# A change to a kernel

A Trainium2 kernel in raw Bass. Each change is traced through the code before it is run; then its result is given, and at the end why.

## The inputs

From the reference program:

~~~python
D_MODEL = 1024
BATCH = 1
SEQ = 256
DEPTH = 2
CHUNK = 64
Q_BLOCK = 128
A_HEADS = 8
A_HEAD_DIM = 64
A_WIDTH = A_HEADS * A_HEAD_DIM
IDX_HEADS = 8
IDX_DIM = 64
TOPK_MAX = 256
B_HEADS = 8
B_Q_LORA = 384
B_KV_LORA = 256
B_NOPE = 64
B_ROPE = 32
B_QK = B_NOPE + B_ROPE
B_V = 64
B_WIDTH = B_HEADS * B_V
ROPE_BASE = 10000.0
REL_BUCKETS = 32
REL_MAX_DIST = 128
D_FF = 2816
CONV_W = 3
EPS = 1e-6
IN_SIZES = (A_WIDTH, A_WIDTH, A_WIDTH,
            IDX_HEADS * IDX_DIM, IDX_DIM, IDX_HEADS,
            B_Q_LORA, B_KV_LORA, B_ROPE,
            D_MODEL, D_MODEL)
IN_COLS = 3 * A_WIDTH + IDX_HEADS * IDX_DIM + IDX_DIM + IDX_HEADS + B_Q_LORA + B_KV_LORA + B_ROPE + 2 * D_MODEL
DEPTH_2 = 1
CTX_LEN = 256
GRID_W = 64
H_A = 4
DK_A = 128
DV_A = 128
C_A = H_A * DV_A
SHORT_CONV = 5
H_B = 8
N_B = 64
C_B = H_B * N_B
LORA_W = 64
LORA_A = 64
LORA_G = 128
A_COLS = 4 * C_A + 4 * H_A
B_COLS = 3 * C_B + 2 * LORA_W + 2 * LORA_A + LORA_G
N_GROUPS = 4
EXPERTS_PER_GROUP = 8
def setup_inputs(seed=0):
    out = dict(first_inputs(seed))
    for name, value in second_inputs(seed + 1).items():
        if name != "x":
            out[name + "_2"] = value
    return out
def setup_inputs(seed=0):
    import zlib
    import numpy as np
    out = dict(_drawn_inputs(seed))
    spreads = {}
    factors = {'rel_bias': 2.832,
     'a_q_norm': 8.0,
     'a_k_norm': 6.389,
     'b_cq_norm': 8.0,
     'b_ckv_norm': 7.262,
     'b_q_norm': 8.0,
     'b_k_norm': 8.0,
     'b_gate': 8.0,
     'conv_b': 3.935,
     'c_ctx_2': 23.728,
     'ada_b_2': 6.837,
     'norm_mix_g_2': 5.797,
     'norm_ffn_g_2': 23.212,
     'gdn_a_log_2': 4.444,
     'gdn_onorm_g_2': 49.494,
     'rwkv_w2_2': 36.0,
     'rwkv_a0_2': 8.0,
     'rwkv_a2_2': 3.142,
     'rwkv_k_k_2': 53.176,
     'rwkv_k_a_2': 6.174,
     'rwkv_lnx_g_2': 64.0,
     'rwkv_lnx_b_2': 200.0,
     'router_grp_b_2': 200.0,
     'router_exp_b_2': 64.0,
     'ctx_2': 8.0,
     'rwkv_w0_2': 8.0}
    for name, (base, spread) in spreads.items():
        noise = np.random.default_rng([zlib.crc32(name.encode()), seed]).standard_normal(out[name].shape)
        drawn = base * np.exp(spread * noise) if base else spread * noise
        out[name] = __import__('jax').numpy.asarray(drawn.astype(out[name].dtype))
    for name, factor in factors.items():
        out[name] = (out[name] * factor).astype(out[name].dtype)
    return out
~~~

## The kernel

This version passes the check below. Parts that the changes do not touch are left out, as marked.

~~~python
import math
from contextlib import ExitStack
from itertools import chain, zip_longest
import concourse.bass as bass
import numpy as np
from concourse import mybir
ALU = mybir.AluOpType
ACT_F = mybir.ActivationFunctionType
AX = mybir.AxisListType.X
F32 = mybir.dt.float32
U8 = mybir.dt.uint8
P = 128
# ... lines 13 to 21 left out
ROPE = 32
# ... lines 23 to 35 left out
RH = 8
N_EXP = 32
CH = 64
# ... lines 39 to 56 left out
def offsets(parts):
    out, at = {}, 0
# ... lines 59 to 61 left out
    out["all"] = at
    return out
COL = offsets([(f"{n}{l}", w) for l in range(DEPTH) for n, w in (
    ("mix", KD), ("ffn", KD), ("aq", 1), ("ak", 1), ("cq", 3), ("ckv", 2), ("bq", 1), ("bk", 1),
    ("conv", 4 * 2 * FT))] + [("ada_b", 48), ("c", KD), ("cc", KD), ("mix2", KD), ("ffn2", KD), ("gconv", 60)])
ROW = offsets([("mu", B_COLS), ("w0", 1024), ("a0", 1024), ("k_k", 512), ("k_a", 512), ("r_k", 512),
               ("lnx_g", 512), ("lnx_b", 512), ("a_log", 8), ("dt", 8), ("onorm", 128), ("rb", 36), ("fin", D)])
K1 = offsets([("ident", P), ("cos", TT * 16), ("sin", TT * 16), ("hidden", TT * S), ("bucket", 2 * S - 1), ("flip", P)])
# ... lines 70 to 76 stand in the diff
def kept_row(n):
    return 4 * (n % 8) + 64 * (n // 8 % 2)
def constants():
    k1 = np.zeros((P, K1["all"]), np.float32)
    k1[:, K1["ident"]:K1["ident"] + P] = np.eye(P)
    k1[:, K1["flip"]:K1["flip"] + P] = np.eye(P)[::-1]
    half = ROPE // 2
    inv = np.float32(10000.0) ** (-np.arange(half, dtype=np.float32) / np.float32(half))
    ang = np.arange(S, dtype=np.float32)[:, None] * inv[None, :]
    for m in range(TT):
        k1[:, K1["cos"] + m * 16:K1["cos"] + m * 16 + 16] = np.cos(ang[m * P:(m + 1) * P])
        k1[:, K1["sin"] + m * 16:K1["sin"] + m * 16 + 16] = np.sin(ang[m * P:(m + 1) * P])
        tq = m * P + np.arange(P)
        ok = (np.arange(S)[None, :] // 64) <= (tq // 64)[:, None]
        k1[:, K1["hidden"] + m * S:K1["hidden"] + (m + 1) * S] = np.where(ok, 0.0, HIDDEN)
    rel = np.arange(-(S - 1), S)
# ... lines 93 to 96 left out
    k1[bucket, K1["bucket"] + np.arange(2 * S - 1)] = 1.0
    k2a = np.zeros((P, K2A["all"]), np.float32)
    k2 = np.zeros((P, K2["all"]), np.float32)
    s, t = np.arange(P)[:, None], np.arange(P)[None, :]
    i, j = np.arange(P)[:, None] % CH, np.arange(CH)[None, :]
    def put_a(name, a):
        k2a[:, K2A[name]:K2A[name] + a.shape[1]] = a
    def put(name, a):
        k2[:, K2[name]:K2[name] + a.shape[1]] = a
    put_a("shift", 0.5 * (np.abs(s - t) == 1) - 1.0 * (s == t))
    put_a("shift_n", 0.5 * ((s == 0) & (t == P - 1)))
    put_a("shift_p", 0.5 * ((s == P - 1) & (t == 0)))
    put("reset16", np.broadcast_to(1.0 * (np.arange(T2 * P) % 16 != 0), (P, T2 * P)))
    put("reset4", np.broadcast_to(1.0 * (np.arange(T2 * P // 16) % 4 != 0), (P, T2 * P // 16)))
    for d in range(2):
        before = (s < t) if d == 0 else (s > t)
# ... lines 113 to 116 left out
        put_a(f"cum{d}", 1.0 * incl - 1.0 * (early & same))
        put_a(f"cumx{d}", 1.0 * (before & same) - 1.0 * (early & same))
# ... lines 119 to 123 left out
        put_a(f"col3{d}", c3)
        near = (i < j) if d == 0 else (i > j)
        far = (i > j) if d == 0 else (i < j)
        put_a(f"strictT{d}", 1.0 * near)
        put_a(f"nstrictT{d}", -1.0 * near)
        put_a(f"inclT{d}", 1.0 * (near | (i == j)))
# ... lines 130 to 136 stand in the diff
    k3[:, K3["earlier"]:K3["earlier"] + P] = 1.0 * (s < t)
    k3[:, K3["iota"]:K3["iota"] + 512] = np.arange(512.0)
    k3[:, K3["slot"]:K3["slot"] + 1] = s
    k3[:, K3["skip"]:K3["skip"] + 8] = -1e6 * (s != kept_row(np.arange(8)))
    k3[:, K3["spare"]:K3["spare"] + 20] = np.where(s == kept_row(np.arange(20)), 2.0 * S + np.arange(20) % 16, 1e6)
    k3[:, K3["index"]:K3["index"] + 8] = np.arange(8.0)
    k3[:, K3["ones"]:K3["ones"] + P] = 1.0
    return k1, np.concatenate([k2a, k2, k3], 1)
# ... lines 145 to 152 left out
    def __init__(self, base, at=0):
        self.base, self.at = base, at
# ... lines 155 to 167 left out
def build(nc, stream, experts_in, experts_out, cols, rows, k1, k2, lora, x_in, ctx_in, rel_bias, out):
    sizes = slab_sizes()
    starts = np.concatenate([[0], np.cumsum(sizes)]).tolist()
    with ExitStack() as ctx:
# ... lines 172 to 178 left out
        cc = sb("columns", [P, COL["all"]])
# ... lines 180 to 211 left out
        def program(PE=None, DVE=None, ACT=None, POOL=None, SP=None):
# ... lines 213 to 262 left out
            def load_expert(g, mark=None):
# ... lines 264 to 266 left out
                full = expert_full[slot_of[g]] if w < N_EXP else extra_full[3 * ((w - N_EXP) // 2) + g % 3]
                slot = expert_slots[slot_of[g]]
                if w < N_EXP:
                    if SP:
                        if mark:
                            SP.wait_ge(done[mark[0]], mark[1])
                        if g % 3 < 2:
                            e = w + g % 3
                            SP.dma_start(slot, experts_in[P * e:P * e + P, :]).then_inc(full, 16)
                        else:
                            SP.dma_start(slot.rearrange("p (a b) -> p a b", a=2),
                                         experts_out[P * w:P * w + 2 * P, :].rearrange("(a p) b -> p a b", a=2))\
                                .then_inc(full, 16)
                elif POOL:
                    POOL.wait_ge(done[mark[0]], mark[1])
                    at = w - N_EXP
                    if g % 3 < 2:
                        row_ = bass.IndirectOffsetOnAxis(ap=rows_i[:, at + g % 3:at + g % 3 + 1], axis=0)
                        POOL.indirect_dma_start(out=slot, out_offset=None, in_=experts_in, in_offset=row_,
                                                bounds_check=N_EXP * P - 1, oob_is_err=False).then_inc(full, 16)
                    else:
                        for j in range(2):
                            row_ = bass.IndirectOffsetOnAxis(ap=rows_i[:, at + j:at + j + 1], axis=0)
                            POOL.indirect_dma_start(out=slot[:, 2 * D * j:2 * D * j + 2 * D], out_offset=None,
                                                    in_=experts_out, in_offset=row_,
                                                    bounds_check=N_EXP * P - 1, oob_is_err=False).then_inc(full, 16)
# ... lines 293 to 344 left out
            copy_act = lambda dst, src: nc.scalar.activation(dst, src, ACT_F.Copy)
            in_columns = lambda a: a.rearrange("p h n -> p (h n)")
            turn_blocks = lambda dst, src: nc.vector.transpose(in_columns(dst), in_columns(src))
            def pe_after(fn, *marks):
                if PE:
                    for who, n in marks:
                        PE.wait_ge(done[who], n)
                    fn().then_inc(pe_done, 1)
                c.pe += 1
                return "pe", c.pe
            def dve_after(fn, *marks):
                if DVE:
                    for who, n in marks:
                        DVE.wait_ge(done[who], n)
                    fn().then_inc(dve_done, 1)
                c.dve += 1
                return "dve", c.dve
            def act_after(fn, *marks):
                if ACT:
                    for who, n in marks:
                        ACT.wait_ge(done[who], n)
                    fn().then_inc(act_done, 1)
                c.act += 1
                return "act", c.act
            def pool_after(fn, *marks):
                if POOL:
                    for who, n in marks:
                        POOL.wait_ge(done[who], n)
                    fn().then_inc(pool_done, 1)
                c.pool += 1
                return "pool", c.pool
# ... lines 376 to 421 left out
            kc2 = get(3240)
# ... lines 423 to 437 left out
            def k2a(name, n=P, at=0):
                return kc2[:, K2A[name] + at:K2A[name] + at + n]
# ... lines 440 to 466 left out
            def modulation_products(j, b):
                g, part = divmod(j, 4)
# ... lines 469 to 505 left out
            def context_rows(mark):
                if SP:
                    SP.wait_ge(done[mark[0]], mark[1])
                    SP.dma_start(ctx_sb, ctx_in.rearrange("b (m p) d -> p (b m) d", p=P)).then_inc(ctx_full, 16)
                    SP.dma_start(kc2[:, 0:K2A["all"]], k2[:, 0:K2A["all"]]).then_inc(block2_full, 16)
# ... lines 511 to 1134 left out
            def project(T, s, w):
# ... lines 1136 to 1146 left out
                if b % 2:
                    part_mark[T, s] = out_act(b, lambda: copy_act(o, v), p)
                else:
                    part_mark[T, s] = out_dve(b, lambda: nc.vector.tensor_copy(o, v), p)
            def shift(s, seqs=(0, 1)):
                at = PARTS[s][0]
                for seq in seqs:
                    n = used_columns(s, seq)
                    both = []
                    for i in range(2):
# ... lines 1157 to 1159 left out
                        def products():
                            mm(bank[b][:, 0:n], k2a("shift"), bc[:, 2 * seq + i, at:at + n], start=True, stop=False)
                            return mm(bank[b][:, 0:n], k2a("shift_n" if i == 0 else "shift_p"),
# ... lines 1163 to 1205 left out
            chainmem = [get(4, RH, CH) for _ in range(2)]
# ... lines 1207 to 1211 left out
            rbs, rks, avs = [[get(RH, CH) for _ in range(2)] for _ in range(3)]
# ... lines 1213 to 1224 left out
            y = after_mu(TT, RH, CH)
            products_room = [pool_room, after_mu(512)]
            dcols = [[small(4, 3) for _ in range(2)] for _ in range(2)]
            bonus, bonus_add, rsk, stat = small(TT, RH), small(2, RH), small(T2, RH), small(4, RH)
# ... lines 1229 to 1244 left out
            for T in range(T2):
# ... lines 1246 to 1254 left out
                def low_out():
                    last = copy_act(flat(loT[:, T, :, :]), bank[b][:, 0:2 * P])
                    return copy_act(gT[:, T - 2, :], bank[b][:, 2 * P:3 * P]) if T >= 2 else last
# ... lines 1258 to 1271 left out
                    project(T, 2, w2)
                    if T == 3:
                        close_slab()
                    yield
                yield from shift(2)
            all4 = lambda a: a.unsqueeze(1).to_broadcast([P, 4, P])
# ... lines 1278 to 1283 stand in the diff
            def chain_unit(n, d):
                seq, step = divmod(n, 2)
                par, late = n % 2, seq == 1
                T = 2 * seq + (step if d == 0 else 1 - step)
                pr = pair[d]
                by_head = pr.rearrange("p g (i w n) -> p (g i) w n", i=4, w=2)
                by_chunk = pr.rearrange("p c (i w n) -> p c i w n", i=4, w=2)
                full = [pr[:, b, :].rearrange("p (h n) -> p h n", n=CH) for b in range(2)]
                X, Xt, Mt, Y, N0, Wt, U = Xs[d], Xts[d], Mts[d], Ys[d], N0s[d], Wts[d], Us[d]
                rb, rk, av, st, ak = rbs[d], rks[d], avs[d], states[d], Ys[d]
# ... lines 1294 to 1296 left out
                head_of = lambda q: 2 * (q % 4) + q // 4
                mask = lambda name: by8(k2a(f"{name}{d}", CH))
                ready, before = prepared[n, d], step_end.get((n - 1, d), (shifted[0], shifted[2]))
                first = 0 if d == 0 else 1
                def by_position(w, A, B):
                    for i in range(4):
                        for g, c_ in QUADS:
# ... lines 1304 to 1314 stand in the diff
                p = pe_after(key_products, *ready, *before)
                def key_masks():
                    last = tt(ak, by_head[:, :, 0, :], mask("strictT"), ALU.mult)
                    return tt(rk, by_head[:, :, 1, :], mask("inclT"), ALU.mult) if late else last
                m_keys = dve_after(key_masks, p)
                yield
                def turned_products():
                    last = by_position(0, bT, aT)
                    return by_position(1, bT, rT) if late else last
                p = pe_after(turned_products, m_keys)
                def turned_masks():
                    link(tt(Mt, by_head[:, :, 0, :], mask("nstrictT"), ALU.mult))
                    link(tt(Mt, Mt, by8(eye), ALU.add))
                    link(tt(Xt, Mt, mask("lv0T"), ALU.mult))
                    last = turn_blocks(X, Xt)
                    return tt(rb, by_head[:, :, 1, :], mask("inclT"), ALU.mult) if late else last
# ... lines 1331 to 1356 stand in the diff
                    for i in range(4):
                        for c_, g in QUADS:
                            q = 4 * g + i
                            last = mm(by_chunk[half[g], c_, i, 0, :], aa[half[c_], head_of(q), :], Xt[half[c_], q, :],
                                      start=True, stop=True)
                    return last
                p_wt = pe_after(keys_turned, m_xt)
                m_wt = act_after(lambda: copy_act(Wt, by_chunk[:, :, :, 0, :]), p_wt)
                yield
                moved = pr[:, 1, :].rearrange("p (w i n) -> p w i n", w=2, i=4)[:, 0, :, :]
                def state_values(c_):
                    for i in range(4):
                        for g in range(2):
                            h = 2 * i + g
                            last = mm(moved[half[g], i, :], kd[half[c_], h, :], v[half[c_], h, :], start=(i == 0), stop=False)
                    return last
                def values():
                    for q in range(RH):
                        for c_ in range(2):
                            mm(full[0][half[c_], q, :], Xt[half[c_], q, :], av[half[c_], head_of(q), :],
# ... lines 1377 to 1380 left out
                for c_ in (first, 1 - first):
                    hc = half[c_]
                    def correct(g):
                        for i in range(4):
                            last = mm(full[0][hc, 4 * g + i, :], Wt[half[g], c_, i, :], N0[half[g], c_, i, :],
# ... lines 1386 to 1390 left out
                    m_u = dve_after(lambda: nc.vector.tensor_copy(U[hc, :, :], full[0][hc, :, :]), p)
                    yield
                    def move():
                        if c_ != first:
                            state_values(c_)
                        for i in range(4):
                            for g in range(2):
                                last = mm(moved[half[g], i, :], bb[hc, 2 * i + g, :], U[hc, 4 * g + i, :],
# ... lines 1399 to 1409 left out
                if late:
                    def outputs():
                        for i in range(4):
                            for g in range(2):
                                q = 4 * g + i
                                for c_ in range(2):
                                    mm(by_head[half[c_], q, 0, :], rb[half[c_], q, :], U[half[c_], q, :],
                                       start=(i == 0), stop=False)
                                for c_ in range(2):
                                    last = mm(by_head[half[c_], q, 0, :], rk[half[c_], q, :], v[half[c_], head_of(q), :],
# ... lines 1420 to 1423 left out
                    def state_outputs():
                        for i in range(4):
                            for g, c_ in QUADS:
                                last = mm(by_head[half[c_], 4 * g + i, 0, :], rT[half[g], i, half[c_]],
                                          N0[half[g], c_, i, :], start=False, stop=(i == 3))
# ... lines 1429 to 1431 left out
                    o = by_head[:, :, 0, :].rearrange("p (g i) n -> p g i n", g=2)
                    if step == 0:
# ... lines 1434 to 1439 left out
            def prep_unit(n, d):
                seq, step = divmod(n, 2)
                par, late = n % 2, seq == 1
                T = 2 * seq + (step if d == 0 else 1 - step)
# ... lines 1444 to 1447 left out
                lo = half[d]
                room, free = prep_end.get(d, prep_start), step_end.get((n - 2, d), ())
# ... lines 1450 to 1454 left out
                p = pe_after(low_rank, *room)
                def unit_keys():
                    link(nc.gpsimd.tensor_tensor(kk, k, row("k_k"), ALU.mult))
                    return nc.gpsimd.tensor_tensor(heads(kk), heads(kk), rsk[:, T, :].unsqueeze(2).to_broadcast([P, RH, CH]),
                                                   ALU.mult)
                g_kk = pool_after(unit_keys, *room)
# ... lines 1461 to 1473 left out
                def running():
                    mm(b0[:, :], k2a(f"cum{d}"), lw, start=True, stop=True)
                    for i in range(4):
                        last = mm(b1[:, 3 * i:3 * i + 3], lw[:, P * i:P * i + P], k2a(f"col3{d}", 3), start=True, stop=True)
# ... lines 1478 to 1486 left out
                if late:
# ... lines 1488 to 1491 left out
                    g_bonus = (pool_after(bonus_fn, m_keys),)
# ... lines 1493 to 1503 left out
                p = pe_after(lambda: mm(b1[:, :], k2a(f"cumx{d}"), lw, start=True, stop=True), a_en)
# ... lines 1505 to 1527 left out
                a_at = act_after(lambda: copy_act(flat(aTs[par][d]), b1[:, :]), p)
                m_rt = ()
                if late:
                    m_rt = (act_after(lambda: copy_act(flat(rTs[par][d]), b0[:, :]), p),)
# ... lines 1532 to 1534 left out
                if late:
                    def bonus_sum():
                        if step == 0:
# ... lines 1538 to 1546 left out
                a_bt = act_after(lambda: copy_act(bTs[d], b0[:, :].rearrange("p (a b) -> p a b", a=4)), p, *used)
# ... lines 1548 to 1559 left out
            ntail = ROW["all"] - nrow
# ... lines 1561 to 1565 left out
            k2_again = Vk.rearrange("p a b c -> p (a b c)")[:, 0:K2["all"]]
# ... lines 1567 to 1573 left out
            rooms = [mid(6, RH, CH) for _ in range(3)]
# ... lines 1575 to 1579 left out
            rooms.append(mid(6, RH, CH))
# ... lines 1581 to 1591 left out
            if SP:
                for d in range(2):
                    SP.wait_ge(pe_done, step_end[2, d][0][1])
                SP.dma_start(rt_, rows[0:1, roff + nrow:roff + ROW["all"]].to_broadcast([P, ntail])).then_inc(tail_full, 16)
# ... lines 1596 to 1600 left out
                SP.dma_start(k2_again, k2[:, K2A["all"]:K2A["all"] + K2["all"]]).then_inc(tail_full, 16)
# ... lines 1602 to 1606 left out
            def finish_tile(m):
# ... lines 1608 to 1610 left out
                room = (lws[0], kks[0])[m]
# ... lines 1612 to 1614 left out
                def centre():
# ... lines 1616 to 1619 left out
                    link(nc.vector.tensor_reduce(var, heads(room), AX, ALU.add))
# ... lines 1621 to 1624 left out
                def finish_y():
# ... lines 1626 to 1629 left out
                    link(tt(heads(room), heads(bc[:, 2 + m, 1024:1536]), wide(bonus[:, m, :]), ALU.mult))
                    link(tt(yf, yf, room, ALU.add))
                    return tt(yf, yf, bk_[:, :], ALU.mult)
                m_y = dve_after(finish_y, a_std, p)
# ... lines 1634 to 1639 left out
                p = pe_after(turn_y, m_y)
                def columns_out():
                    for i in range(4):
                        o = ybT[:, i, :].rearrange("p (r w) -> p w r", w=64)[:, 32 * m:32 * m + 32, :]
                        last = copy_act(o, bk_[:, P * i:P * i + P].rearrange("p (w r) -> p w r", r=4))
# ... lines 1645 to 1653 left out
            def project(j, w):
                nonlocal zz_mark
                i, b = CONV_ORDER[j], CONV_BANKS[j % 3]
                def products():
                    for n, (k, part) in enumerate(K_BACK):
                        if j == 0:
                            PE.wait_ge(u_back[part], 32 if part == 0 else 16)
# ... lines 1661 to 1670 left out
                if i < 12:
                    f = first_token(i) // S
                    out_of[i] = act_after(lambda: copy_act(
                        raw[:, i, f:2, 2:S + 2], bank[b][:, f * S:2 * S].rearrange("p (a b) -> p a b", b=S)), p, *rwkv_end)
                else:
                    out_of[i] = act_after(lambda: nc.scalar.activation(zz[:, i - 12, :], bank[b][:, :], ACT_F.Silu), p)
                    z4 = zz[:, i - 12, :].rearrange("p (h n) -> p h n", h=4)
                    zz_mark = pool_after(lambda: nc.gpsimd.tensor_tensor(z4, z4, tail("onorm", P).unsqueeze(1).to_broadcast([P, 4, P]),
                                                               ALU.mult), out_of[i])
            def taps(i):
# ... lines 1681 to 1691 left out
                def smooth():
                    here = slice(first_token(i), T2 * P)
# ... lines 1694 to 1719 left out
            def inverse_root(at):
                first = first_token(at) // P
                part = rs[:, first:T2, at:at + 4]
                m = dve_after(lambda: nc.vector.tensor_scalar(
                    part, bank[2 if at else 1][:, 8 * first:8 * T2].rearrange("p (t n) -> p t n", n=8)[:, :, at:at + 4], EPS, None, ALU.add),
                    summed[at + 3])
                a = act_after(lambda: nc.scalar.activation(part, part, ACT_F.Sqrt), m)
                yield
                yield dve_after(lambda: nc.vector.reciprocal(part, part), a)
            def gates():
# ... lines 1730 to 1769 left out
                for d, o in enumerate((bk4, bk5)):
                    p = pe_after(lambda: turn_rows(o, gt, d), m_gt)
                    turned.append(act_after(lambda: copy_act(gcr[0:4, d, :], o[0:4, :]), p))
                def running(d):
                    n, nb = T2 * P, T2 * P // 16
                    reset, reset_b = k2n("reset16", n)[0:4, :], k2n("reset4", nb)[0:4, :]
                    way = slice(None, None, 1 if d == 0 else -1)
# ... lines 1777 to 1783 left out
                    here, prev = (slice(1, 4), slice(0, 3)) if d == 0 else (slice(0, 3), slice(1, 4))
# ... lines 1785 to 1837 left out
                for d, o in enumerate((bk4, bk5)):
                    p = pe_after(lambda: turn_rows(o, bk, d), m_order)
                    gates_end.append(act_after(lambda: copy_act(btr[0:4, d, :], o[0:4, :]), p))
# ... lines 1841 to 1859 left out
                nc.gpsimd.memset(one_col, 1.0)
                for d in range(2):
                    last = nc.gpsimd.memset(Ss[d][0].rearrange("p b c -> p (b c)"), 0.0)
                return last
            pads = pool_after(pad_columns, *rwkv_end)
            if POOL:
                POOL.wait_ge(tail_full, 32)
            together([convolve()] + [finish_tile(m) for m in range(TT)] + [gates()], [])
            conv_end = [smoothed[11], *[finished[m] for m in range(TT)]]
# ... lines 1869 to 1877 stand in the diff
                return slice(P * T + CH * c_, P * T + CH * c_ + CH)
            def in_chunks(o, A, B):
                for q in range(RH):
                    for c_ in range(2):
                        last = mm(o[half[c_], q, :], A[half[c_], q, :], B[half[c_], q, :], start=True, stop=True)
                return last
            turned_tile, ready, z_done, oy_mark, stream_free, read_mark = {}, {}, {}, {}, {}, {}
            def turn_tiles():
# ... lines 1886 to 1888 left out
                for T in range(T2):
                    tk = slice(P * T, P * T + P)
# ... lines 1891 to 1898 left out
                    a_v = act_after(lambda: copy_act(cv[:, 8:12, tk], four(bv)), p)
# ... lines 1900 to 1903 left out
            beta_made, decayed = {}, {}
# ... lines 1905 to 1908 left out
            def spread_rows(units, *into):
                for q, d, h, T in units:
                    for o, src in into:
                        for c_ in range(2):
                            last = mm(o[half[c_], q, :], ident[0:4, h:h + 1].to_broadcast([4, CH]),
                                      src[0:4, d, tokens(T, c_)], start=True, stop=True)
                return last
            def differences(n, E, sums):
                link(tt(E, sums, wide64(gc_of[:, n, :, :]), ALU.subtract))
                return tt(eight(E), eight(E), both_ways("inclT"), ALU.mult)
            def decays_ahead(n):
                B = bank[2 * (n % 2) + 1].rearrange("p (q n) -> p q n", n=CH)
                X, Y, EB, E = [rooms[n][:, i, :, :] for i in (0, 3, 4, 5)]
# ... lines 1922 to 1925 left out
                p = pe_after(lambda: spread_rows(units_of(n), (B, gcr)), *beta_made[n - 2], *conv_end)
                def scaled_masks():
                    nc.gpsimd.tensor_tensor(eight(Y), both_ways("strictT"), unit_rk(n), ALU.mult)
                    return nc.gpsimd.tensor_tensor(eight(X), both_ways("inclT"), unit_rk(n), ALU.mult)
                g_masks = pool_after(scaled_masks, p, *conv_end)
                yield
                m_diff = dve_after(lambda: differences(n, E, B), p)
                a_exp = act_after(lambda: nc.scalar.activation(E, E, ACT_F.Exp), m_diff)
                yield
                p = pe_after(lambda: spread_rows(units_of(n), (B, btr)), m_diff)
                yield
                m_beta = dve_after(lambda: tt(EB, E, B, ALU.mult), a_exp, p)
                g_strict = pool_after(lambda: nc.gpsimd.tensor_tensor(eight(EB), eight(EB), eight(Y), ALU.mult),
                                      m_beta, g_masks)
                m_incl = dve_after(lambda: tt(eight(E), eight(E), eight(X), ALU.mult), m_beta, g_masks)
                decayed[n] = (m_diff, m_incl, g_strict)
            def inverse(n):
                late = n >= 2
# ... lines 1944 to 1949 stand in the diff
                    g_masks = pool_after(lambda: nc.gpsimd.tensor_tensor(eight(Y), both_ways("strictT"), unit_rk(n), ALU.mult),
                                         p, *conv_end)
                    m_diff = dve_after(lambda: differences(n, E, A), p)
                    yield
                    a_exp = act_after(lambda: nc.scalar.activation(E, E, ACT_F.Exp), m_diff)
                    m_beta = dve_after(lambda: tt(EB, E, B, ALU.mult), a_exp, p)
                    beta_made[n] = (m_diff, m_beta)
                else:
                    while n not in decayed:
                        yield
                    m_diff, m_beta, g_masks = decayed[n]
                def products():
                    for q, d, h, T in units:
                        for c_ in range(2):
                            k_ = cv[:, 4 + h, tokens(T, c_)]
                            last = mm(A[half[c_], q, :], k_, k_, start=True, stop=True)
                    if late:
                        for q, d, h, T in units:
                            for c_ in range(2):
                                last = mm(B[half[c_], q, :], cv[:, 4 + h, tokens(T, c_)], cv[:, h, tokens(T, c_)],
                                          start=True, stop=True)
                    return last
                p = pe_after(products, m_diff, *([m_beta] if late else []), *conv_end, *stream_free.get(n - 2, ()))
# ... lines 1973 to 1978 stand in the diff
                    last = tt(eight(Xt), eight(Mt), both_ways("lv0T"), ALU.mult)
                    link(last)
                    return turn_blocks(X, Xt)
                m_turned = dve_after(turned_system, p, g_strict)
                if late:
# ... lines 1984 to 2003 stand in the diff
                m_scaled = dve_after(scaled, p)
                yield
                while any(tile_of(n, d) not in turned_tile for d in range(2)):
                    yield
                def keys_turned():
                    for q, d, h, T in units:
                        for c_ in range(2):
                            last = mm((A, B)[c_][:, q, :], kt[half[c_], T, h, :], EB[half[c_], q, :], start=True, stop=True)
                    return last
                p = pe_after(keys_turned, m_scaled, *[mk for d in range(2) for mk in turned_tile[tile_of(n, d)]])
                def negated():
                    nc.scalar.activation(X, A, ACT_F.Copy, scale=-1.0)
                    return nc.scalar.activation(Mt, B, ACT_F.Copy, scale=-1.0)
# ... lines 2017 to 2021 left out
            def recur(n, d):
                late, T = n >= 2, tile_of(n, d)
                tk = slice(P * T, P * T + P)
                Vb, Sb = [bank[4 + 2 * d + i].rearrange("p (h n) -> p h n", h=4) for i in range(2)]
                Wt, XtB, QKt = rooms[n][:, 0:2, :, :], rooms[n][:, 3, :, :], rooms[n][:, 5, :, :]
                U = rooms[n][:, 3:5, :, :].rearrange("p d q n -> p d (q n)")[:, d, :].rearrange("p (h n) -> p h n", h=4)
# ... lines 2028 to 2030 left out
                def values():
                    for h in range(4):
                        for c_ in range(2):
                            last = mm(Vb[half[c_], h, :], XtB[half[c_], 4 * d + h, :], cv[half[c_], 8 + h, tk],
# ... lines 2035 to 2039 left out
                kept = []
                for ci, c_ in enumerate(order):
                    k, hc = 2 * n + ci, half[c_]
                    S_, Sn = Ss[d][k % 4], Ss[d][(k + 1) % 4]
                    more = k < 7
                    if more:
                        ge = gend[:, (2 * T + d) * 2 + c_, :].unsqueeze(2).to_broadcast([P, 4, P])
                        g_faded = pool_after(lambda: nc.gpsimd.tensor_tensor(Sn, S_, ge, ALU.mult), state_mark[k, d])
# ... lines 2048 to 2056 left out
                    if late:
                        kept.append(act_after(lambda: copy_act(U[hc, :, :], Vb[hc, :, :]), p, z_done[n, 0], z_done[n, 1],
# ... lines 2059 to 2068 left out
                read_mark[d] = kept
                if late:
                    Ob = bank[2 * (n % 2) + d].rearrange("p (h n) -> p h n", h=4)
                    o_ = oy[:, T - 2, :, :]
                    def inner():
                        for h in range(4):
                            for c_ in range(2):
                                last = mm(Ob[half[c_], h, :], QKt[half[c_], 4 * d + h, :], U[half[c_], h, :],
                                          start=True, stop=True)
                        return last
                    p = pe_after(inner, *kept, *stream_free[n])
# ... lines 2080 to 2084 left out
                    def outer():
                        for h in range(4):
                            for ci, c_ in enumerate(order):
                                last = mm(Ob[half[c_], h, :], cv[:, h, tokens(T, c_)], Ss[d][(2 * n + ci) % 4][:, h, :],
# ... lines 2089 to 2106 left out
            kc3 = get(K3["all"])
# ... lines 2108 to 2113 left out
            if SP:
                for who, n in gdn_end:
                    SP.wait_ge(done[who], n)
                SP.dma_start(kc3, k2[:, K2A["all"] + K2["all"]:]).then_inc(k3_full, 16)
# ... lines 2118 to 2136 left out
            def output_norm(m):
# ... lines 2138 to 2161 left out
                act_after(lambda: copy_act(yaT[:, :, P * m:P * m + P], bank[m][:, :].rearrange("p (i n) -> p i n", i=4)), p)
# ... lines 2163 to 2555 left out
            def expert_outputs(i):
                hT, Y, ob = hTs[i % 2], Ys[i % 2], 2 + 2 * (i % 2)
# ... lines 2558 to 2637 left out
            def last_rows(m):
# ... lines 2639 to 2648 left out
                m_x = dve_after(add_experts)
# ... lines 2650 to 2655 left out
                m_x = dve_after(add_late, m_x, late_sums[m])
# ... lines 2657 to 2692 left out
def pack(i):
# ... lines 2694 to 2699 left out
    for l in range(DEPTH):
# ... lines 2701 to 2703 left out
        part = lambda j: ada[2 * (j % 4):2 * (j % 4) + 2, :, j // 4].transpose(1, 0, 2).reshape(P, -1)
# ... lines 2705 to 2767 left out
~~~

## The check

Each version is built for the chip and then run in the instruction-level simulator with its race detector on. The run must end, and the outputs must be finite and agree with the reference within bounds. A version can fail by a data race, a semaphore race, a deadlock, NaN or inf, wrong values, a read of memory that it has not written, or a refusal by the build. The simulator fills memory that was never written with NaN and refuses most reads of bytes that still belong to an earlier tile.

## Change 1, to the kernel above

~~~diff
--- before.py
+++ after.py
@@ -70,7 +70,8 @@
 K2A = offsets([("shift", P), ("shift_n", P), ("shift_p", P), ("eye", CH)]
               + [(f"{n}{d}", w) for d in range(2) for n, w in (
                   ("cum", P), ("cumx", P), ("col3", 3), ("strictT", CH), ("nstrictT", CH), ("inclT", CH),
-                  ("lv0T", CH), ("lv1", CH), ("lv2", CH), ("lv3", CH), ("lv4", CH), ("lv5", CH))])
+                  ("lv0T", CH), ("lv1", CH // 2), ("lv2", CH // 2), ("lv3", CH // 2), ("lv4", CH // 2), ("lv5", CH // 2))]
+              + [("room", 5 * CH)])
 K2 = offsets([("reset16", T2 * P), ("reset4", T2 * P // 16), ("last0", P), ("last1", P)])
 K3 = offsets([("earlier", P), ("iota", 512), ("slot", 1), ("skip", 8), ("spare", 20), ("index", 8), ("ones", P)])
 NEXP_SLOT = 8
@@ -130,7 +131,8 @@
         part = lambda b: (i // b != j // b) & (i // (2 * b) == j // (2 * b))
         put_a(f"lv0T{d}", 1.0 * (i == j) - 1.0 * (part(1) & near))
         for level in range(1, LEVELS):
-            put_a(f"lv{level}{d}", 1.0 * (i == j) - 1.0 * (part(2 ** level) & far))
+            changed = np.arange(CH) // 2 ** level % 2 == d
+            put_a(f"lv{level}{d}", (1.0 * (i == j) - 1.0 * (part(2 ** level) & far))[:, changed])
         put(f"last{d}", 1.0 * ((s % CH == (CH - 1 if d == 0 else 0)) & same))
     put_a("eye", 1.0 * (i == j))
     k3 = np.zeros((P, K3["all"]), np.float32)
@@ -1278,6 +1280,7 @@
             half = [slice(0, CH), slice(CH, P)]
             QUADS = ((0, 0), (1, 1), (0, 1), (1, 0))
             by8 = lambda a: a.unsqueeze(1).to_broadcast([P, RH, CH])
+            by8_half = lambda a: a.unsqueeze(1).to_broadcast([P, RH, CH // 2])
             eye = k2a("eye", CH)
             exp_scale = math.exp(-0.5)
             keys_used, step_end, prepared, y_mark = {}, {}, {}, {}
@@ -1304,11 +1307,36 @@
                             last = mm(by_head[half[c_], 4 * g + i, w, :], A[half[g], i, half[c_]], B[half[g], i, half[c_]],
                                       start=True, stop=True)
                     return last
-                def in_chunk(o, A, B):
-                    for q in range(RH):
-                        for c_ in range(2):
-                            last = mm(o[half[c_], q, :], A[half[c_], q, :], B[half[c_], q, :], start=True, stop=True)
-                    return last
+                H2 = CH // 2
+                made, kept = slice(H2 * d, H2 * d + H2), slice(H2 * (1 - d), H2 * (1 - d) + H2)
+                apart = lambda a, level: a.rearrange("p q (n w b) -> p q n w b", w=2, b=2 ** level)[:, :, :, d, :]
+                rows_of = lambda a, level: a.rearrange("p q (n b) -> p q n b", b=2 ** level)
+                across = lambda q, c_: c_
+                def system_products(level):
+                    X_ = apart(X, level)
+                    for i in range(4):
+                        for q in (i, 4 + i):
+                            for c_ in range(2):
+                                last = mm(by_head[half[across(q, c_)], q, 0, 0:H2], Mt[half[c_], q, :], X_[half[c_], q, :, :],
+                                          start=True, stop=True)
+                    return last
+                def inverse_products():
+                    for i in range(4):
+                        for q in (i, 4 + i):
+                            for c_ in range(2):
+                                o = half[across(q, c_)]
+                                last = mm(by_head[o, q, 0, 0:H2], Xt[half[c_], q, :], Y[half[c_], q, made],
+                                          start=True, stop=True)
+                    return last
+                def turned_inverse():
+                    for i in range(4):
+                        for q in (i, 4 + i):
+                            for c_ in range(2):
+                                o = half[across(q, c_)]
+                                last = mm(by_head[o, q, 0, :], Y[half[c_], q, :], Xt[half[c_], q, :], start=True, stop=True)
+                    return last
+                def turn_inverse():
+                    return turn_blocks(Xt, X)
                 def key_products():
                     last = by_position(0, kT, aT)
                     return by_position(1, kT, rT) if late else last
@@ -1331,26 +1359,29 @@
                 keys_used[n, d] = p
                 m_x = dve_after(turned_masks, p)
                 yield
+                m_xt = m_x
                 def key_values():
                     for q in range(RH):
                         h = head_of(q)
                         for c_ in range(2):
-                            last = mm(full[1][half[c_], h, :], ak[half[c_], q, :], v[half[c_], h, :], start=True, stop=True)
+                            last = mm(by_head[half[c_], h, 1, :], ak[half[c_], q, :], v[half[c_], h, :],
+                                      start=True, stop=True)
                     return last
                 p_av = pe_after(key_values, m_x)
-                m_av = act_after(lambda: copy_act(av, full[1]), p_av)
-                m_xt = m_av
+                m_av = act_after(lambda: copy_act(av, by_head[:, :, 1, :]), p_av)
+                g_kept = pool_after(lambda: nc.gpsimd.tensor_copy(Y[:, :, kept], by8_half(eye[:, kept])), p_av)
                 for level in range(1, LEVELS):
-                    p = pe_after(lambda: in_chunk(full[0], Mt, X), m_x)
-                    m_y = dve_after(lambda: tt(Y, full[0], by8(k2a(f"lv{level}{d}", CH)), ALU.mult), p)
+                    p = pe_after(lambda: system_products(level), m_x, *([m_av] if level == 1 else []))
+                    m_y = dve_after(lambda: tt(rows_of(Y[:, :, made], level), rows_of(by_head[:, :, 0, 0:H2], level),
+                                               rows_of(by8_half(k2a(f"lv{level}{d}", H2)), level), ALU.mult), p)
                     yield
                     if level < LEVELS - 1:
-                        p = pe_after(lambda: in_chunk(full[0], Xt, Y), m_y, m_xt)
-                        m_x = act_after(lambda: copy_act(X, full[0]), p)
-                        m_xt = dve_after(lambda: turn_blocks(Xt, X), m_x)
+                        p = pe_after(inverse_products, m_y, m_xt)
+                        m_x = act_after(lambda: copy_act(apart(X, level), rows_of(by_head[:, :, 0, 0:H2], level)), p)
+                        m_xt = dve_after(turn_inverse, m_x)
                     else:
-                        p = pe_after(lambda: in_chunk(full[1], Y, Xt), m_y, m_xt)
-                        m_xt = act_after(lambda: copy_act(Xt, full[1]), p)
+                        p = pe_after(turned_inverse, m_y, m_xt, g_kept)
+                        m_xt = act_after(lambda: copy_act(Xt, by_head[:, :, 0, :]), p)
                     yield
                 m_n0 = dve_after(lambda: tt(N0[:, first, :, :], st, dcol[:, :, 0:1].to_broadcast([P, 4, CH]), ALU.mult), p)
                 def keys_turned():
@@ -1869,9 +1900,9 @@
             by_d = kc2[:, K2A["cum0"]:K2A["all"]].rearrange("p (d n) -> p d n", d=2)
             eight = lambda a: a.rearrange("p (d h) n -> p d h n", d=2)
             wide64 = lambda a: a.rearrange("p d h -> p (d h)").unsqueeze(2).to_broadcast([P, RH, CH])
-            def both_ways(name):
+            def both_ways(name, n=CH):
                 at = K2A[f"{name}0"] - K2A["cum0"]
-                return by_d[:, :, at:at + CH].unsqueeze(2).to_broadcast([P, 2, 4, CH])
+                return by_d[:, :, at:at + n].unsqueeze(2).to_broadcast([P, 2, 4, n])
             def tile_of(n, d):
                 return 2 * (n // 2) + (n % 2 if d == 0 else 1 - n % 2)
             def tokens(T, c_):
@@ -1944,6 +1975,26 @@
                 A, B = [bank[2 * (n % 2) + i].rearrange("p (q n) -> p q n", n=CH) for i in range(2)]
                 X, Mt, Xt, Y, EB, E = [rooms[n][:, i, :, :] for i in range(6)]
                 units = units_of(n)
+                H2 = CH // 2
+                flat_room = rooms[n].rearrange("p i q n -> p (i q n)")
+                def directions(i, step):
+                    at = RH * CH * i
+                    return flat_room[:, at:at + 2 * (4 * CH + step)].rearrange("p (d m) -> p d m", d=2)[:, :, 0:4 * CH]
+                made = directions(3, H2).rearrange("p d (h w b) -> p d h w b", w=2, b=H2)[:, :, :, 0, :]
+                def system_products(level):
+                    b = 2 ** level
+                    for q in range(RH):
+                        for c_ in range(2):
+                            x_ = X[half[c_], q, :].rearrange("p (r w b) -> p r w b", w=2, b=b)[:, :, q // 4, :]
+                            last = mm(A[half[c_], q, 0:H2], Mt[half[c_], q, :], x_, start=True, stop=True)
+                    return last
+                def inverse_products():
+                    for q in range(RH):
+                        for c_ in range(2):
+                            at = H2 * (q // 4)
+                            last = mm(A[half[c_], q, 0:H2], Xt[half[c_], q, :], Y[half[c_], q, at:at + H2],
+                                      start=True, stop=True)
+                    return last
                 if not late:
                     p = pe_after(lambda: spread_rows(units, (A, gcr), (B, btr)),
                                  *gates_end, *[finished[m] for m in range(TT)], out_of[CONV_ORDER[11]])
@@ -1973,6 +2024,12 @@
                 g_strict = g_masks if late else pool_after(
                     lambda: nc.gpsimd.tensor_tensor(eight(EB), eight(EB), eight(Y), ALU.mult), m_beta, g_masks)
                 yield
+                def kept_columns():
+                    for d in range(2):
+                        at = H2 * (1 - d)
+                        last = nc.gpsimd.tensor_copy(eight(Y)[:, d, :, at:at + H2],
+                                                     eye[:, at:at + H2].unsqueeze(1).to_broadcast([P, 4, H2]))
+                    return last
                 def turned_system():
                     link(tt(Mt, A, EB, ALU.mult))
                     link(tt(Mt, Mt, eye.unsqueeze(1).to_broadcast([P, RH, CH]), ALU.add))
@@ -1984,20 +2041,27 @@
                     dve_after(lambda: tt(E, B, E, ALU.mult), p)
                 yield
                 a_x = a_xt = m_turned
+                g_kept = pool_after(kept_columns, m_turned)
                 for level in range(1, LEVELS):
                     if level > 1:
                         yield
-                    p = pe_after(lambda: in_chunks(A, Mt, X), a_x, m_turned)
-                    m_y = dve_after(lambda: tt(eight(Y), eight(A), both_ways(f"lv{level}"), ALU.mult), p)
+                    p = pe_after(lambda: system_products(level), a_x, m_turned)
+                    m_y = dve_after(lambda: tt(made, eight(A)[:, :, :, 0:H2], both_ways(f"lv{level}", H2), ALU.mult), p)
                     yield
                     if level < LEVELS - 1:
-                        p = pe_after(lambda: in_chunks(A, Xt, Y), m_y, a_xt)
-                        a_x = act_after(lambda: copy_act(X, A), p)
+                        p = pe_after(inverse_products, m_y, a_xt)
+                        def changed_out():
+                            for d in range(2):
+                                b = 2 ** level
+                                x_ = eight(X)[:, d, :, :].rearrange("p h (r w b) -> p h r w b", w=2, b=b)[:, :, :, d, :]
+                                last = copy_act(x_, eight(A)[:, d, :, 0:H2].rearrange("p h (r b) -> p h r b", b=b))
+                            return last
+                        a_x = act_after(changed_out, p)
                         a_xt = dve_after(lambda: turn_blocks(Xt, X), a_x)
                     else:
                         while n + 2 in (2, 3) and n + 2 not in decayed:
                             yield
-                        p = pe_after(lambda: in_chunks(B, Y, Xt), m_y, a_xt, *decayed.get(n + 2, ()))
+                        p = pe_after(lambda: in_chunks(B, Y, Xt), m_y, a_xt, g_kept, *decayed.get(n + 2, ()))
                 def scaled():
                     link(tt(Y, B, wide64(beta_of[:, n, :, :]), ALU.mult))
                     return tt(EB, Y, wide64(egc_of[:, n, :, :]), ALU.mult)
~~~

### Trace

1. Hunks in order.
 - `K2A`: lv1..lv5 shrink from 64 to 32 columns per direction, and a single `("room", 5 * CH)` goes after both directions.
 - `constants`: each level mask keeps only its `changed` columns.
 - `by8_half`: a 32-column broadcast.
 - `chain_unit`: `in_chunk` gives way to half-width products in `by_head[..., 0, ...]`. `av` leaves through `by_head[:, :, 1, :]`. Pool fills `Y[:, :, kept]`.
 - `both_ways` gains `n`. `by_d` stays as context.
 - `inverse`: half-width products in bank A, a `directions` view of room 3 (Y), a Pool `kept_columns`, and an ACT `changed_out`.

2. `K2A` sizes. The head (shift, shift_n, shift_p, eye) is 3*128 + 64 = 448. A direction was 128+128+3+64*3+64+5*64 = 835 columns and is now 515+160 = 675. The total was 448+1670 = 2118 and is now 448+1350+320 = 2118. The load `kc2[:, 0:K2A["all"]]` and the offset of `K2` inside `k2` keep their sizes, so there is no space question. "room" has no `put_a`, but `np.zeros` gives it zeros in DRAM and the DMA writes them, so its bytes are initialised.

3. Do the reduced masks select the right columns? For d=0, `far` is i>j, so a nonzero off-diagonal column lies in the lower block, where j // b % 2 == 0 == d. For d=1, `far` is i<j and the column lies in the upper block, 1 == d. `apart(a, level)` picks `[:, :, :, d, :]` of (n w b) with w=2, the same set in the same order. Level 1, d=0 takes columns 0,1,4,5,...; level 5, d=1 takes 32..63. Other columns have a mask of identity only. `by8_half(k2a(f"lv{level}{d}", H2))` uses the name with its own offset, so both directions are right here.

4. Algebra in `chain_unit`. Y in stored order needs only the changed columns, and the product Xt^T Y for those is what X takes. Unchanged columns of X stay put, since the block-unit structure leaves them alone. At level 5, b=32, so `made` is 0:32 for d=0 and 32:64 for d=1, which is natural order. `kept` carries `eye`, so the full-width `turned_inverse` reads a full natural Y. It holds.

5. Is Pool's write of `Y[:, :, kept]` ordered? Y and `ak` are the same buffer `Ys[d]`. `g_kept` waits `p_av`, the matmuls that read `ak`, while DVE writes only `made`. Those columns are disjoint, and DVE's first write also follows a product issued behind `m_x` and `m_av`. The last reader waits `g_kept`. `eye` lies in `kc2`, loaded long before. Pool touches only SBUF, as its rules require.

6. PSUM in `chain_unit`. `by_head` covers both banks, and w=0 and w=1 of one q share a bank. `copy_act(av, by_head[:, :, 1, :])` therefore shares banks with `system_products(1)`, which could collide. Level 1 adds `m_av` to its waits, closing that. Middle trip, level 3: PE waits `m_x`, whose ACT copy followed the inverse products, which followed `m_y`. So both the DVE read and the ACT read of the banks are finished. `turn_inverse` reads X after `m_x`, and the next ACT write to X follows a PE product waiting on `m_xt`. The last trip waits `m_y, m_xt, g_kept`. `m_n0` needs only `p`, no PSUM operand. `keys_turned` waits `m_xt` before writing w=0 again.

7. The `directions` view. `at` = 512*3 and step = 32. The slice is 576 long, split by d into 288, then cut to 256. For d=1 the start is 288 = 256+32, so `w=0` gives columns 32..63 of heads 4..7; for d=0 it gives 0..31 of heads 0..3. The last element for d=1 is 288+3*64+31 = 511, inside room 3. `kept_columns` writes the other halves after `m_turned`; by then `g_strict`, which read Y, has been waited for by `turned_system`. The final product waits `g_kept`.

8. `changed_out` issues two ACT copies and the increment sits on the second; ACT is a strict FIFO. Each copy has p plus three free dimensions. `eight(A)[:, d, :, 0:H2]` with b=2 gives 4x16x2, in the products' order. The PE reads of X wait `a_x`. No ordering hole appears.

9. Does `both_ways` still find direction 1? The view is `kc2[:, K2A["cum0"]:K2A["all"]].rearrange("p (d n) -> p d n", d=2)`. Its width is 1670, because "room" is included, so each half is 835. Direction 1's constants now start 675 after `cum0`, not 835. For `strictT`, `at` = 259, so d=0 reads 259..322 correctly. d=1 reads 835+259 = 1094; within direction 1 that is 419, where `inclT1` is 387..450 and `lv0T1` is 451..514. It gets 32 columns of `inclT1` followed by 32 of `lv0T1`. The slice stays in bounds, and nothing refuses it.

10. Following on for d=1:
 - `inclT`: 835+387-675 = 547, which is `lv2` and `lv3` side by side.
 - `lv0T`: 611, the `lv4` and `lv5` columns.
 - `lv1`: 675, the start of "room", all zeros; `lv2`..`lv5` also fall in "room".
 
 So at every level the d=1 `made` columns of Y become zero; at levels 1 to 4 the inverse product is zero, and ACT writes zeros into X. The backward inverse loses the changed columns at each level. The causal and decay masks are wrong too. Every unit has heads of both directions, so this is reached on every schedule.

11. Could this become inf first? `differences` multiplies by the misread mask before `Exp`. Some products get the wrong sign, so exponents are positive over up to about 28 tokens. An overflow needs an average decay above roughly 3 per token; the gate lines and a_log draw are left out. Where the misread strict mask is nonzero, E is exp(0) or a decaying exponential, so the system matrix does not blow up. Finite wrong numbers are likelier than inf. `output_norm` scales but does not repair the backward content.

12. Weighing. Sections with `k2a(name)` are sound, and the new orders close. The surviving fault is the fixed split of `by_d` across a block that now has "room" only at its end. It is deterministic and affects the backward scan of all heads. The forecast is wrong values, with overflow as the smaller alternative.

Verdict before the run: it gives wrong values (chance of passing: 2 in 100).

### Result

The version produced NaN or inf.

~~~text
NonfiniteError: dt.float32@arena_set+17309:[[40512, 128], [1, 512]]_acted has 1108 nonfinite elements, 1.690673828125%
~~~

## Trying a fix

Step 9 found this: `by_d` splits 1670 columns, "room" included. The message's 512-column ScalarE output with 1108 nonfinite elements is likely an `Exp` of `E` behind the misread backward mask. The repair must split only the 1350 columns of the two directions.

~~~diff
--- before.py
+++ after.py
@@ -1898,5 +1898,5 @@
             together([convolve()] + [finish_tile(m) for m in range(TT)] + [gates()], [])
             conv_end = [smoothed[11], *[finished[m] for m in range(TT)]]
-            by_d = kc2[:, K2A["cum0"]:K2A["all"]].rearrange("p (d n) -> p d n", d=2)
+            by_d = kc2[:, K2A["cum0"]:K2A["room"]].rearrange("p (d n) -> p d n", d=2)
             eight = lambda a: a.rearrange("p (d h) n -> p d h n", d=2)
             wide64 = lambda a: a.rearrange("p d h -> p (d h)").unsqueeze(2).to_broadcast([P, RH, CH])
~~~

With the slice ending at `K2A["room"]`, each half is 675 columns wide, so `inclT`, `strictT`, `lv0T` and `lv1` to `lv5` all resolve to direction 1's own constants, and the exponents are masked as before. No allocation, transfer, count or wait changes. The remaining risk is an order or value fault in the half-width products of `inverse` that the early stop hid; steps 7 and 8 show none. Chance of passing: 90 in 100.

The patched version passed the check.

The passing run confirms that ending `by_d` at `K2A["room"]` cures the fault, and it bears out the printed half-width products together; the patched version was not run on a chip. It does not prove that `Exp` was the failing instruction. The patch adds no order and gives up no part of the change. The printed code shows no second view that splits `K2A` into equal parts.

## Why change 1 failed

`rearrange("p (d n) -> p d n", d=2)` knows no names: it cuts at half the width. Before the change `K2A["all"]` was also the end of direction 1, so the halves matched; a block appended once breaks that.

In the misread `inclT`, the -1 entries of `lv2` flip decays into growth, and misplaced ones of `lv3` keep positive differences, before `Exp`. A chip would be harmed too, since the same arithmetic reads the wrong masks.

The trace in hindsight. Steps 9 and 10 found the cause; step 11 chose the wrong symptom. It rightly put `Exp` after the misread mask, then judged that "Finite wrong numbers are likelier than inf", partly because E is harmless where the strict mask is nonzero. That ignores `tt(EB, E, B, ALU.mult)` followed by the multiplication with Y: a zero mask does not erase an inf, it makes NaN. A nonfinite E is also reported on the way, whatever masks follow.

Its reach of "about 28 tokens" is also low: rows 56 to 59 against columns 28 to 31 give up to 31, so about 88/31, or 2.8, of decay per token suffices. The printed `'gdn_a_log_2': 4.444` inflates a quantity named as a log, which pointed to large decays; the gate lines that would give the exact size are left out. Step 10's claim that ACT writes zeros into X holds only while everything stays finite.

To carry over. When a block is appended to a constants layout, check every view that splits it into equal parts. If the misread mask feeds an `Exp`, work out the sign of the exponent at each nonzero entry, and do not count on a later zero mask to remove an inf.
